# A change to a kernel

A Trainium2 kernel in Tile. Each change is traced through the code before it is run; then its result is given, and at the end why.

## The inputs

From the reference program:

~~~python
D_MODEL = 1024
BATCH = 1
SEQ = 1024
DEPTH = 2
N_A = max(1, DEPTH // 2)
N_B = DEPTH - N_A
HGRN_HEADS = 8
HGRN_DK = D_MODEL // HGRN_HEADS
HGRN_DV = D_MODEL // HGRN_HEADS
HGRN_FDIM = HGRN_HEADS * HGRN_DK
HGRN_CHUNK = 16
SB_HEADS = 8
SB_HEAD_DIM = 128
SB_DIM = SB_HEADS * SB_HEAD_DIM
SB_QBLOCK = 128
PEER_HEADS = 4
PEER_NKEYS = 128
PEER_N = PEER_NKEYS * PEER_NKEYS
PEER_DK = 256
PEER_TOPK = 16
PEER_TOKEN_BLOCK = 128
NORM_EPS = 1e-6
kernel_name = 'hgrn2_stickbreak_peer_yoco'
_drawn_inputs = setup_inputs
def setup_inputs(seed: int = 0) -> dict:
    key = jax.random.key(seed)
    ks = jax.random.split(key, 22)
    D = D_MODEL
    def nrm(k, shape, std):
        return jax.random.normal(k, shape, jnp.float32) * std
    return {
        'x': nrm(ks[0], (BATCH, SEQ, D), 1.0),
        'c': nrm(ks[1], (BATCH, D), 1.0),
        'ada_w': nrm(ks[2], (DEPTH, D, 6 * D), 0.5 * D ** -0.5),
        'ada_b': nrm(ks[3], (DEPTH, 6 * D), 0.02),
        'norm_mix_g': 1.0 + nrm(ks[4], (DEPTH, D), 0.02),
        'norm_ffn_g': 1.0 + nrm(ks[5], (DEPTH, D), 0.02),
        'hgrn_w_in': nrm(ks[6], (N_A, D, 2 * HGRN_FDIM + 2 * D), D ** -0.5),
        'hgrn_lb_logits': nrm(ks[7], (N_A + 1, HGRN_FDIM), 0.5),
        'hgrn_onorm_g': 1.0 + nrm(ks[8], (N_A, D), 0.02),
        'hgrn_w_out': nrm(ks[9], (N_A, D, D), D ** -0.5),
        'kv_ada_w': nrm(ks[10], (D, 2 * D), 0.5 * D ** -0.5),
        'kv_ada_b': nrm(ks[11], (2 * D,), 0.02),
        'kv_norm_g': 1.0 + nrm(ks[12], (D,), 0.02),
        'kv_w': nrm(ks[13], (D, 2 * SB_DIM), D ** -0.5),
        'sb_w_q': nrm(ks[14], (N_B, D, SB_DIM), D ** -0.5),
        'sb_w_out': nrm(ks[15], (N_B, SB_DIM, D), SB_DIM ** -0.5),
        'peer_w_q': nrm(ks[16], (DEPTH, D, PEER_HEADS * PEER_DK), D ** -0.5),
        'peer_subkeys': nrm(ks[17], (DEPTH, PEER_HEADS, 2, PEER_NKEYS, PEER_DK // 2), (PEER_DK // 2) ** -0.5),
        'peer_u': nrm(ks[18], (DEPTH, PEER_N, D), D ** -0.5),
        'peer_v': nrm(ks[19], (DEPTH, PEER_N, D), PEER_HEADS ** -0.5),
        'final_norm_g': 1.0 + nrm(ks[20], (D,), 0.02),
    }
def setup_inputs(seed=0):
    import zlib
    import numpy as np
    out = dict(_drawn_inputs(seed))
    spreads = {}
    factors = {'norm_mix_g': 6.387,
     'norm_ffn_g': 37.152,
     'hgrn_lb_logits': 3.934,
     'hgrn_onorm_g': 8.0,
     'kv_ada_b': 6.29,
     'kv_norm_g': 28.028,
     'final_norm_g': 8.099}
    for name, (base, spread) in spreads.items():
        noise = np.random.default_rng([zlib.crc32(name.encode()), seed]).standard_normal(out[name].shape)
        drawn = base * np.exp(spread * noise) if base else spread * noise
        out[name] = __import__('jax').numpy.asarray(drawn.astype(out[name].dtype))
    for name, factor in factors.items():
        out[name] = (out[name] * factor).astype(out[name].dtype)
    return out
~~~

## The kernel

This version passes the check below.

~~~python
import math
from contextlib import ExitStack, nullcontext
import numpy as np
import concourse.bass as bass
import concourse.tile as tile
from concourse import mybir
from concourse.masks import make_identity
from concourse._compat import with_exitstack
F32 = mybir.dt.float32
BF16 = mybir.dt.bfloat16
I32 = mybir.dt.int32
U32 = mybir.dt.uint32
AF = mybir.ActivationFunctionType
ALU = mybir.AluOpType
PSUM = bass.MemoryType.PSUM
DRAM = bass.MemoryType.DRAM
EPS = 1e-6
G0 = [[0, 1], [2, 3, 4], [5, 6, 7]]
G1 = [[0, 1, 2, 3], [4, 5, 6, 7]]
GH, GMAX = 3, 4
TAIL = 2
PRE = 0
FREE = 1
LEAD, RLEAD = 100, 60
NC = 2
NEG = -3.0e38
T0, PERIOD = 305.0, 207.0
W0 = [(5, 230), (250, T0 + 2 * PERIOD - 25), (T0 + 1.8 * PERIOD, T0 + 5 * PERIOD - 60)]
W1 = [(T0 + 4.7 * PERIOD, T0 + 8.2 * PERIOD), (T0 + 7.9 * PERIOD, T0 + 11.8 * PERIOD)]
@with_exitstack
def tile_model(ctx, tc, x, cin, small, ada, w_in, w_out, kvada, kvw, sbq, sbo, wq, subk, tab0, tab1, out):
    nc = tc.nc
    V, S, G, T = nc.vector, nc.scalar, nc.gpsimd, nc.tensor
    cp = ctx.enter_context(tc.tile_pool(name="cp", bufs=1))
    sp = ctx.enter_context(tc.tile_pool(name="sp", bufs=1))
    bp = ctx.enter_context(tc.tile_pool(name="bp", bufs=1))
    pp = ctx.enter_context(tc.tile_pool(name="pp", bufs=1, space=PSUM))
    dp = ctx.enter_context(tc.tile_pool(name="dp", bufs=1, space=DRAM))
    BUFS = dict(wt=4, h=8, T=2, K=2, g=7, hn2=1, hq=2, gs=1, st=1)
    PBUFS = dict(ps=2, pj=2, po=1, pq=1, va=2)
    seq = [0]
    def unit(tag, shape=(128, 1024)):
        seq[0] += 1
        return bp.tile(list(shape), F32, tag=tag, name=f"{tag}_{seq[0]}", bufs=BUFS[tag])
    spare_half = []
    def half_tile():
        if not spare_half:
            t = unit("g", (128, 2048))
            spare_half.extend([t[:, 0:1024], t[:, 1024:2048]])
        return spare_half.pop(0)
    def ktile():
        return unit("K", (128, 4096))
    def group_tile(n=GMAX):
        t = unit("T", (128, 1024 * GMAX))
        spare = [t[:, 1024 * i:1024 * i + 1024] for i in range(n, GMAX)]
        return t[:, 0:1024 * n].rearrange("p (k t) -> p k t", k=8), spare
    def parts(t):
        return [t[:, 1024 * i:1024 * i + 1024] for i in range(4)]
    def at(t):
        tc.cur_priority = int(20 * t) + 10
    def sm(tag, shape, dt=F32, bufs=2):
        seq[0] += 1
        return sp.tile(list(shape), dt, tag=tag, name=f"{tag}_{seq[0]}", bufs=bufs)
    def bank(tag="ps"):
        seq[0] += 1
        return pp.tile([128, 512], F32, tag=tag, name=f"{tag}_{seq[0]}", bufs=PBUFS[tag])
    last = {}
    def after(key):
        return tc.issue_after(last[key]) if key in last else nullcontext()
    def load(dst, ap):
        last["load"] = nc.sync.dma_start(out=dst, in_=ap).ins
    def hold(ap, places):
        if not places:
            return wload(ap)
        t = places.pop(0)
        load(t, ap)
        return t.rearrange("p (k n) -> p k n", k=8)
    def wload(ap, tag="wt", shape=(128, 8, 128)):
        t = unit(tag, shape)
        load(t if len(shape) == 2 else t.rearrange("p k n -> p (k n)"), ap)
        return t
    crow, trow = unit("wt", (128, 1024))[0:1, :], unit("wt", (128, 1024))[0:1, :]
    nc.sync.dma_start(out=crow, in_=cin)
    sml = cp.tile([128, small.shape[1]], F32, name="sml")
    nc.sync.dma_start(out=sml, in_=small)
    adab = sml[:, 8:104]
    nmg, nfg = sml[:, 104:120], sml[:, 120:136]
    kvg, kvb = sml[:, 136:144], sml[:, 144:160]
    fin = sml[:, 184:192]
    ong, lbl = sml[:, 160:168], sml[:, 168:184]
    ident = cp.tile([128, 128], F32, name="ident")
    make_identity(nc, ident)
    anti = cp.tile([128, 128], F32, name="anti")
    G.memset(anti, 0.0)
    G.affine_select(out=anti, in_=anti, compare_op=ALU.not_equal, fill=1.0, base=-127, pattern=[[1, 128]], channel_multiplier=1)
    ones = cp.tile([128, 128], F32, name="ones")
    G.memset(ones, 1.0)
    nhalf = cp.tile([128, GH, 8], F32, name="nhalf")
    G.memset(nhalf, -0.5)
    iota16 = cp.tile([128, 16], F32, name="iota16")
    G.iota(iota16, pattern=[[1, 16]], base=0, channel_multiplier=0, allow_small_or_imprecise_dtypes=True)
    amask = cp.tile([128, 128], I32, name="amask")
    neg = cp.tile([128, 1], F32, name="neg")
    G.memset(neg, -1.0)
    start = cp.tile([128, GH * 8, 16], BF16, name="start")
    G.memset(start, 0.0)
    G.memset(start[:, :, 0:1], 1.0)
    delta = cp.tile([128, 32], F32, name="delta")
    G.memset(delta, 0.0)
    for i in range(4):
        G.affine_select(out=delta, in_=delta, compare_op=ALU.not_equal, fill=1.0, base=-32 * i, pattern=[[-1, 32]], channel_multiplier=1)
    def zero_where(t, pattern, base, cm, op):
        G.affine_select(out=t, in_=t, compare_op=op, fill=0.0, base=base, pattern=pattern, channel_multiplier=cm)
    mk = []
    for lvl in range(3):
        m = sm("qr", [128, 128 * GMAX], bufs=1)[:, 0:128]
        G.memset(m, 1.0)
        if lvl == 0:
            zero_where(m, [[1, 128]], 0, -1, ALU.is_ge)
            v3 = m.rearrange("p (c j) -> p c j", j=16)
            zero_where(v3, [[-16, 8], [0, 16]], 0, 1, ALU.is_ge)
        else:
            B = 16 << (lvl - 1)
            v3 = m.rearrange("p (c two j) -> p c two j", two=2, j=B)
            G.memset(v3[:, :, 0, :], 0.0)
            z = v3[:, :, 1, :]
            n = 128 // (2 * B)
            zero_where(z, [[-2 * B, n], [0, B]], 0, 1, ALU.is_ge)
            zero_where(z, [[2 * B, n], [0, B]], B - 1, -1, ALU.is_ge)
        mi = cp.tile([128, 128], I32, name=f"mk{lvl}")
        V.tensor_copy(mi, m)
        mk.append(mi)
    m = sm("qr", [128, 128 * GMAX], bufs=1)[:, 0:128]
    G.memset(m, 0.0)
    G.affine_select(out=m, in_=m, compare_op=ALU.is_gt, fill=1.0, base=-127, pattern=[[1, 128]], channel_multiplier=1)
    V.tensor_copy(amask, m)
    NSC = 2
    scTs = []
    for i in range(NSC):
        t = cp.tile([128, 128], F32, name=f"scT{i}")
        G.memset(t, 0.0)
        scTs.append(t)
    hts = [unit("h") for _ in range(8)]
    def row_bcast(col, k0, n, tag):
        ps = bank(tag)
        for k in range(n):
            T.transpose(ps[:, 128 * k:128 * k + 128], col[:, k0 + k:k0 + k + 1].to_broadcast([128, 128]), ident)
        return ps
    S.activation(trow, crow, AF.Tanh, scale=0.5)
    V.scalar_tensor_tensor(crow, trow, 1.0, crow, op0=ALU.add, op1=ALU.mult)
    act_c = unit("hn2")
    for half in range(2):
        c = slice(512 * half, 512 * half + 512)
        ps = bank()
        T.matmul(ps, lhsT=ones[0:1, :], rhs=crow[:, c], start=True, stop=True)
        S.activation(act_c[:, c], ps, AF.Copy, scale=0.5)
    lb = cp.tile([128, 8], F32, name="lb")
    fb = cp.tile([128, 8], F32, name="fb")
    fa = cp.tile([128, 8], F32, name="fa")
    onh = cp.tile([128, 8], F32, name="onh")
    V.tensor_sub(lb, lbl[:, 0:8], lbl[:, 8:16])
    S.activation(lb, lb, AF.Sigmoid)
    V.tensor_scalar(out=fb, in0=lb, scalar1=-0.5, scalar2=0.5, op0=ALU.mult, op1=ALU.add)
    V.tensor_scalar(out=fa, in0=lb, scalar1=0.5, scalar2=0.5, op0=ALU.mult, op1=ALU.add)
    V.tensor_scalar_mul(onh, ong, 0.5)
    modc = [cp.tile([128, 48], F32, name=f"modc{l}") for l in range(2)]
    modk = cp.tile([128, 16], F32, name="modk")
    def mod_cols(dst, src_ap, n, bias, tags):
        acc = sm("macc", [128, 16])
        for g in range(n):
            w = tags[g % len(tags)]
            w = half_tile() if isinstance(w, str) else w
            load(w, src_ap[g])
            V.scalar_tensor_tensor(w, w, 1.0, act_c, op0=ALU.mult, op1=ALU.mult, accum_out=acc[:, g:g + 1])
        V.tensor_add(dst[:, 0:n], acc[:, 0:n], bias)
    LATE = ["half"]
    def mod(l, m, tags):
        mod_cols(modc[l][:, 8 * m:8 * m + 8], ada[l, 8 * m:8 * m + 8], 8, adab[:, 48 * l + 8 * m:48 * l + 8 * m + 8], tags)
    def fold_gain(scale, gain):
        V.scalar_tensor_tensor(scale, scale, 1.0, gain, op0=ALU.add, op1=ALU.mult)
    def mods_mix(l, tags):
        mod(l, 0, tags[:8])
        mod(l, 1, tags[-8:])
        fold_gain(modc[l][:, 8:16], nmg[:, 8 * l:8 * l + 8])
    def mods_ffn(l):
        mod(l, 2, LATE)
        mod(l, 3, LATE)
        mod(l, 4, LATE)
        fold_gain(modc[l][:, 32:40], nfg[:, 8 * l:8 * l + 8])
    def mods_out(l):
        mod(l, 5, LATE)
    def rstd_of(src, scratch, tag):
        n = len(scratch)
        ss = sm(f"ss_{tag}", [128, 2])
        for i, t in enumerate(scratch):
            S.activation(t, src[:, 1024 // n * i:1024 // n * (i + 1)], AF.Square, accum_out=ss[:, i:i + 1])
        r = sm(f"rstd_{tag}", [128, 1])
        if n == 2:
            G.tensor_tensor(out=ss[:, 0:1], in0=ss[:, 0:1], in1=ss[:, 1:2], op=ALU.add)
        G.tensor_scalar(out=r, in0=ss[:, 0:1], scalar1=1.0 / 1024, scalar2=EPS, op0=ALU.mult, op1=ALU.add)
        G.tensor_tensor(out=r, in0=r, in1=nhalf[:, 0, 0:1], op=ALU.pow)
        return r
    def normed(h, dst):
        r = rstd_of(h, [dst], "mix")
        S.activation(dst, h, AF.Copy, scale=r)
        return dst
    def normed_blocks(blocks):
        return [normed(hts[b], t) for b, t in zip(blocks, parts(ktile()))]
    def norm_T(hs, dst, scale, shift, rev=False):
        for half in range(2):
            ps = bank()
            for j in range(4):
                k = 4 * half + j
                if rev:
                    T.matmul(ps[:, 128 * j:128 * j + 128], lhsT=hs[:, 128 * k:128 * k + 128], rhs=anti, start=True, stop=True)
                else:
                    T.transpose(ps[:, 128 * j:128 * j + 128], hs[:, 128 * k:128 * k + 128], ident)
            for j in range(4):
                k = 4 * half + j
                src = ps[:, 128 * j:128 * j + 128]
                if j % 2:
                    last["norm"] = S.activation(dst[:, k, :], src, AF.Identity, scale=scale[:, k:k + 1], bias=shift[:, k:k + 1]).ins
                else:
                    V.tensor_scalar(out=dst[:, k, :], in0=src, scalar1=scale[:, k:k + 1], scalar2=shift[:, k:k + 1], op0=ALU.mult, op1=ALU.add)
    def blk(i):
        return slice(128 * i, 128 * i + 128)
    def mix_row(l, half):
        g = unit("gs", (128, 512))
        S.copy(g, row_bcast(modc[l], 16 + 4 * half, 4, "ps"))
        return g
    def mix_out(oT, blocks, w_ap, l, t0, t1):
        n = len(blocks)
        at(t0)
        for half in range(2):
            at(t0 + (t1 - t0) * half / 2)
            gsb = mix_row(l, half)
            ws = [wload(w_ap[4 * half + c]) for c in range(4)]
            for i, b in enumerate(blocks):
                at(t0 + (t1 - t0) * (half * n + i) / (2 * n))
                ps = bank()
                for c in range(4):
                    for k in range(8):
                        T.matmul(ps[:, blk(c)], lhsT=oT[:, k, blk(i)], rhs=ws[c][:, k, :], start=(k == 0), stop=(k == 7))
                V.tensor_tensor(out=ps, in0=gsb, in1=ps, op=ALU.mult)
                hh = hts[b][:, 512 * half:512 * half + 512]
                V.tensor_tensor(out=hh, in0=hh, in1=ps, op=ALU.add)
    state = unit("st", (128, 8, 128))
    G.memset(state, 0.0)
    R = {}
    sc_i = [0]
    def hgrn_group(blocks, t0, t1):
        at(t0)
        d = t1 - t0
        n = len(blocks)
        hT, _ = group_tile(n)
        for b in blocks:
            if b in G0[0]:
                load(hts[b], x[blk(b), :])
            else:
                with tc.issue_after(last["w_in"]):
                    load(hts[b], x[blk(b), :])
        with after("norm0"):
            hss = normed_blocks(blocks)
        for i, hs in enumerate(hss):
            norm_T(hs, hT[:, :, blk(i)], modc[0][:, 8:16], modc[0][:, 0:8])
        oT, spare = group_tile(n)
        last["w_in"] = last["load"]
        r8 = sm("r8", [128, GH, 8])
        for hd in range(8):
            at(t0 + 0.67 * d * hd / 8)
            hgrn_head(n, hd, hT, oT, r8, [])
            if hd == 3:
                gsb = [mix_row(0, 0)]
            if hd % 4 == 3:
                norm_heads(n, hd // 4, oT, r8)
        last["w_in"] = last["load"]
        mix_route(oT, blocks, gsb, spare, t0 + 0.67 * d, t1)
    def mix_route(oT, blocks, gsb, spare, t0, t1):
        n = len(blocks)
        d = t1 - t0
        when = [t0 + d * (0.2 + 0.8 * i / n) for i in range(n)]
        at(t0)
        hT, spare2 = group_tile(n)
        held = spare + spare2 + parts(ktile())
        early_ws = []
        if blocks == G0[0]:
            work = [hts[7 - i] for i in range(n)]
            early_ws = hts[2:6]
        else:
            p = parts(ktile())
            work = p[:n]
            held += hts[blocks[-1] + 1:] + p[n:]
            early_ws = held[8:]
        ws = []
        def part_mix(half, i):
            b = blocks[i]
            ps = bank()
            for c in range(4):
                for k in range(8):
                    T.matmul(ps[:, blk(c)], lhsT=oT[:, k, blk(i)], rhs=ws[c][:, k, :], start=(k == 0), stop=(k == 7))
            V.tensor_tensor(out=ps, in0=gsb[half], in1=ps, op=ALU.mult)
            hh = hts[b][:, 512 * half:512 * half + 512]
            V.tensor_tensor(out=hh, in0=hh, in1=ps, op=ALU.add)
        early = 1 if len(held) >= 8 else n
        for half in range(2):
            at(t0)
            ws[:] = [hold(w_out[4 * half + c], early_ws if half else []) for c in range(4)]
            if half == 0:
                for i in range(n):
                    part_mix(0, i)
                gsb.append(mix_row(0, 1))
        for i in range(early):
            part_mix(1, i)
        wqs = []
        for j in range(8):
            at(when[0])
            wqs.append(hold(wq[0, j], held))
        skt = wload(subk[0])
        last["wq"] = last["load"]
        for i, b in enumerate(blocks):
            if early <= i + 1 < n:
                at(when[i] + 0.1 * d / n)
                part_mix(1, i + 1)
            at(when[i])
            with after("norm") if i else nullcontext():
                hs = normed(hts[b], work[i])
            norm_T(hs, hT[:, :, blk(i)], modc[0][:, 32:40], modc[0][:, 24:32])
            sc = work[i].rearrange("p (j m) -> p j m", j=8)
            for j in range(8):
                ps = bank("pj")
                for k in range(8):
                    T.matmul(ps[:, 0:128], lhsT=wqs[j][:, k, :], rhs=hT[:, k, blk(i)], start=(k == 0), stop=(k == 7))
                qr = sm("qr", [128, 128 * GMAX], bufs=1)
                S.copy(qr[:, 0:128], ps[:, 0:128])
                ps = bank()
                T.matmul(ps[:, 0:128], lhsT=qr[:, 0:128], rhs=skt[:, j, :], start=True, stop=True)
                c = S.copy(sc[:, j], ps[:, 0:128])
                if i == 0 and j == 7:
                    norm7.append(c.ins)
                if i == 0 and j == FREE:
                    last["norm0"] = c.ins
                    norm00.append(c.ins)
            with after("best") if i else nullcontext():
                best_of(0, b, sc)
            best0.append(last["best"])
    def best_of(l, b, sc):
        eg = sm("eg", [128, 2, 64], bufs=GMAX)
        for j in range(8):
            if j % 2 == 0:
                s, ix = sm("s", [128, 2, 16]), sm("ix", [128, 2, 16], U32)
            top16(s[:, j % 2, :], ix[:, j % 2, :], sc[:, j], sc[:, j])
            if j % 2:
                pick(eg, j // 2, s, ix)
        R[l, b] = route(l, b, eg)
    def norm_heads(n, half, oT, r8):
        r = r8[:, 0:n, 4 * half:4 * half + 4]
        V.tensor_scalar(out=r, in0=r, scalar1=1.0 / 128, scalar2=EPS, op0=ALU.mult, op1=ALU.add)
        G.tensor_tensor(out=r, in0=r, in1=nhalf[:, 0:n, 0:4], op=ALU.pow)
        for i in range(n):
            ps = bank()
            for j in range(4):
                T.transpose(ps[:, blk(j)], r8[:, i, 4 * half + j:4 * half + j + 1].to_broadcast([128, 128]), ident)
            o = oT[:, 4 * half:4 * half + 4, blk(i)]
            last["tail"] = V.tensor_tensor(out=o, in0=o, in1=ps.rearrange("p (a t) -> p a t", a=4), op=ALU.mult).ins
    def hgrn_head(n, hd, hT, oT, r8, tags):
        W = 128 * n
        kt = ktile()
        q1, q2, q3, q0, k0, P, kd, k1, vv, k2 = (kt[:, 128 * GH * i:128 * GH * i + W] for i in range(10))
        thq, thf, thg = q1, q2, q3
        fg, kk, k3, kT = k0, k1, P, P
        gt = oT[:, hd, 0:W]
        sq = k2
        for m in range(4):
            w = wload(w_in[hd, m], tags[m] if m < len(tags) else "wt")
            ps = bank("pj")
            pw = ps[:, 0:W]
            if m != 2:
                for k in range(8):
                    T.matmul(pw, lhsT=w[:, k, :], rhs=hT[:, k, 0:W], start=(k == 0), stop=(k == 7))
            else:
                for i in range(n):
                    for k in range(8):
                        T.matmul(ps[:, blk(i)], lhsT=hT[:, k, blk(i)], rhs=w[:, k, :], start=(k == 0), stop=(k == 7))
            if m == 0:
                S.activation(thf, pw, AF.Tanh, scale=0.5)
                S.activation(fg, thf, AF.Identity, scale=fb[:, hd:hd + 1], bias=fa[:, hd:hd + 1])
                V.tensor_scalar_max(fg, fg, lb[:, hd:hd + 1])
                S.activation(kk, fg, AF.Copy, scale=-0.5, bias=0.5)
                V.tensor_tensor_scan(out=P, data0=start[:, 0:8 * n].rearrange("p c j -> p (c j)"), data1=fg, initial=1.0, op0=ALU.max, op1=ALU.mult)
                V.reciprocal(out=kd, in_=P)
                V.tensor_tensor(out=kd, in0=kd, in1=kk, op=ALU.mult)
            elif m == 1:
                S.activation(thq, pw, AF.Tanh, scale=0.5)
                V.scalar_tensor_tensor(q0, thq, 1.0, pw, op0=ALU.add, op1=ALU.mult)
                V.tensor_tensor(out=q0, in0=q0, in1=P, op=ALU.mult)
            elif m == 2:
                S.copy(vv, pw)
            else:
                S.activation(thg, pw, AF.Tanh, scale=0.5)
                V.scalar_tensor_tensor(gt, thg, 1.0, pw, op0=ALU.add, op1=ALU.mult)
        F = sm("F", [128, 6, GH * 8], bufs=1)
        L32, L64, L128 = sm("L32", [128, GH * 4]), sm("L64", [128, GH * 2]), sm("L128", [128, GH])
        Pc = P.rearrange("p (c two j) -> p c two j", two=2, j=16)
        Le, Lo = Pc[:, :, 0, 15], Pc[:, :, 1, 15]
        a32, a64 = (t.rearrange("p (c two) -> p c two", two=2)[:, 0:m] for t, m in ((L32, 2 * n), (L64, n)))
        G.tensor_tensor(out=L32[:, 0:4 * n], in0=Le, in1=Lo, op=ALU.mult)
        G.tensor_tensor(out=L64[:, 0:2 * n], in0=a32[:, :, 0], in1=a32[:, :, 1], op=ALU.mult)
        G.tensor_tensor(out=L128[:, 0:n], in0=a64[:, :, 0], in1=a64[:, :, 1], op=ALU.mult)
        def fac(i, a):
            return F[:, i, 0:8 * n].rearrange("p (m a c) -> p m a c", a=2, c=a)
        f1, g1, f2, g2, f3, g3 = fac(0, 1), fac(3, 1), fac(1, 2), fac(4, 2), fac(2, 4), fac(5, 4)
        f1w, g1w, f2w, g2w = fac(0, 2), fac(3, 2), fac(1, 4), fac(4, 4)
        G.memset(f1[:, :, 0, 0], 1.0)
        G.tensor_copy(f1[:, :, 1, 0], Le)
        G.tensor_copy(g1[:, :, 0, 0], L32[:, 0:4 * n])
        G.tensor_copy(g1[:, :, 1, 0], Lo)
        for t, tw, g, gw, L, m, c in ((f2, f1w, g2, g1w, a32, 2 * n, 2), (f3, f2w, g3, g2w, a64, n, 4)):
            G.tensor_copy(t[:, :, 0, :], tw[:, :, 0, :])
            G.tensor_tensor(out=t[:, :, 1, :], in0=tw[:, :, 1, :], in1=L[:, :, 0:1].to_broadcast([128, m, c]), op=ALU.mult)
            G.tensor_copy(g[:, :, 1, :], gw[:, :, 1, :])
            G.tensor_tensor(out=g[:, :, 0, :], in0=gw[:, :, 0, :], in1=L[:, :, 1:2].to_broadcast([128, m, c]), op=ALU.mult)
        def scaled(eng, o, i, f):
            r = "p (c j) -> p c j"
            eng.tensor_tensor(out=o.rearrange(r, j=16), in0=i.rearrange(r, j=16), in1=f.to_broadcast([128, 8 * n, 16]), op=ALU.mult)
        scaled(V, k0, kd, P.rearrange("p (c j) -> p c j", j=16)[:, :, 15:16])
        scaled(G, q1, q0, F[:, 0, 0:8 * n, None])
        scaled(G, k1, kd, F[:, 3, 0:8 * n, None])
        scaled(G, q2, q0, F[:, 1, 0:8 * n, None])
        scaled(G, k2, kd, F[:, 4, 0:8 * n, None])
        scaled(G, q3, q0, F[:, 2, 0:8 * n, None])
        scaled(G, k3, kd, F[:, 5, 0:8 * n, None])
        pk = bank()
        for i in range(n):
            T.transpose(pk[:, blk(i)], k3[:, blk(i)], ident)
        S.copy(kT, pk[:, 0:W])
        hp = bank("po")
        po, pss = hp[:, 0:384], hp[:, 384:384 + GH]
        for i in range(n):
            c = blk(i)
            c0 = slice(128 * i, 128 * i + 64)
            c1 = slice(128 * i + 64, 128 * i + 128)
            ps = bank()
            T.matmul(ps[:, 0:128], lhsT=kd[:, c], rhs=q0[:, c], start=True, stop=True)
            T.matmul(ps[:, 128:256], lhsT=k0[:, c], rhs=q0[:, c], start=True, stop=True)
            T.matmul(ps[:, 256:384], lhsT=k1[:, c], rhs=q1[:, c], start=True, stop=True)
            T.matmul(ps[0:64, 384:448], lhsT=k2[:, c0], rhs=q2[:, c1], start=True, stop=True)
            sT = scTs[sc_i[0] % NSC]
            sc_i[0] += 1
            for lvl in range(3):
                V.copy_predicated(sT, mk[lvl], ps[:, 128 * lvl:128 * lvl + 128])
            S.copy(sT[0:64, 64:128], ps[0:64, 384:448])
            T.matmul(po[:, c], lhsT=vv[:, c], rhs=sT, start=True, stop=False)
            T.matmul(po[:, c], lhsT=state[:, hd, :], rhs=q3[:, c], start=False, stop=True)
            pst = bank()[:, 0:128]
            T.matmul(pst, lhsT=kT[:, c], rhs=vv[:, c], start=True, stop=True)
            V.scalar_tensor_tensor(state[:, hd, :], state[:, hd, :], L128[:, i:i + 1], pst, op0=ALU.mult, op1=ALU.add)
        S.activation(sq, po[:, 0:W], AF.Square)
        V.scalar_tensor_tensor(oT[:, hd, 0:W], po[:, 0:W], onh[:, hd:hd + 1], gt, op0=ALU.mult, op1=ALU.mult)
        for i in range(n):
            T.matmul(pss[:, i:i + 1], lhsT=sq[:, blk(i)], rhs=ones[:, 0:1], start=True, stop=True)
        V.tensor_copy(r8[:, 0:n, hd], pss[:, 0:n])
    norm00, norm7, best0 = [], [], []
    def route_group(l, blocks, t0, t1):
        at(t0)
        n = len(blocks)
        skt = wload(subk[l])
        hT, _ = group_tile()
        for i, hs in enumerate(normed_blocks(blocks)):
            norm_T(hs, hT[:, :, blk(i)], modc[l][:, 32:40], modc[l][:, 24:32])
        t = ktile()
        sc = [t[:, 1024 * i:1024 * i + 1024].rearrange("p (j m) -> p j m", j=8) for i in range(n)]
        for j in range(8):
            at(t0 + 0.4 * (t1 - t0) * j / 8)
            w = wload(wq[l, j])
            ps = bank("pj")
            for k in range(8):
                T.matmul(ps[:, 0:128 * n], lhsT=w[:, k, :], rhs=hT[:, k, 0:128 * n], start=(k == 0), stop=(k == 7))
            qr = sm("qr", [128, 128 * GMAX], bufs=1)
            S.copy(qr[:, 0:128 * n], ps[:, 0:128 * n])
            ps = bank()
            for i in range(n):
                T.matmul(ps[:, blk(i)], lhsT=qr[:, blk(i)], rhs=skt[:, j, :], start=True, stop=True)
            for i in range(n):
                S.copy(sc[i][:, j], ps[:, blk(i)])
        for i, b in enumerate(blocks):
            at(t0 + (t1 - t0) * (0.1 + 0.9 * i / n))
            best_of(l, b, sc[i])
    def top16(val, idx, src, work):
        V.max(out=val[:, 0:8], in_=src)
        V.max_index(out=idx[:, 0:8], in_max=val[:, 0:8], in_values=src)
        V.match_replace(out=work, in_to_replace=val[:, 0:8], in_values=src, imm_value=NEG)
        V.max(out=val[:, 8:16], in_=work)
        V.max_index(out=idx[:, 8:16], in_max=val[:, 8:16], in_values=work)
    def pick(eg, h, s, ix):
        cand = sm("cand", [128, 16, 16], bufs=1)
        V.tensor_tensor(out=cand, in0=s[:, 0, :, None].to_broadcast([128, 16, 16]), in1=s[:, 1, None, :].to_broadcast([128, 16, 16]), op=ALU.add)
        src = cand.rearrange("p a b -> p (a b)")
        flat = sm("flat", [128, 16], U32)
        top16(eg[:, 1, 16 * h:16 * h + 16], flat, src, src)
        ixf, hlf = sm("ixf", [128, 2, 16]), sm("hlf", [128, 2, 16])
        V.tensor_copy(ixf, ix)
        hl = sm("hl", [128, 2, 16], U32)
        V.tensor_scalar(out=hl[:, 0], in0=flat, scalar1=4, op0=ALU.logical_shift_right, scalar2=None)
        V.tensor_scalar(out=hl[:, 1], in0=flat, scalar1=15, op0=ALU.bitwise_and, scalar2=None)
        V.tensor_copy(hlf, hl)
        oh = sm("oh", [128, 2, 16, 16], bufs=1)
        V.tensor_tensor(out=oh, in0=hlf[:, :, :, None].to_broadcast([128, 2, 16, 16]), in1=iota16[:, None, None, :].to_broadcast([128, 2, 16, 16]), op=ALU.is_equal)
        V.tensor_tensor(out=oh, in0=oh, in1=ixf[:, :, None, :].to_broadcast([128, 2, 16, 16]), op=ALU.mult)
        e12 = sm("e12", [128, 2, 16])
        V.tensor_reduce(out=e12, in_=oh, axis=mybir.AxisListType.X, op=ALU.add)
        last["best"] = V.scalar_tensor_tensor(eg[:, 0, 16 * h:16 * h + 16], e12[:, 0], 128.0, e12[:, 1], op0=ALU.mult, op1=ALU.add).ins
    def route(l, b, eg):
        best = eg[:, 1, :].rearrange("p (h k) -> p h k", h=4)
        mx = sm("mx", [128, 4])
        V.tensor_copy(mx, best[:, :, 0])
        V.tensor_tensor(out=best, in0=best, in1=mx[:, :, None].to_broadcast([128, 4, 16]), op=ALU.subtract)
        S.activation(best, best, AF.Exp)
        sm4 = sm("sm4", [128, 4])
        V.tensor_reduce(out=sm4, in_=best, axis=mybir.AxisListType.X, op=ALU.add)
        V.reciprocal(out=sm4, in_=sm4)
        V.tensor_tensor(out=best, in0=best, in1=sm4[:, :, None].to_broadcast([128, 4, 16]), op=ALU.mult)
        return eg
    def spread(l, b):
        eg = R[l, b]
        ps = bank("pq")
        p4 = ps[:, 0:128].rearrange("p (a q i) -> p a q i", a=2, q=4)
        for q in range(4):
            for j in range(4):
                T.matmul(p4[32 * j:32 * j + 32, :, q, :], lhsT=ident[:, 32 * q:32 * q + 32], rhs=eg[:, :, 16 * j:16 * j + 16], start=True, stop=True)
        ev = sm("ev", [128, 4, 16], I32)
        V.tensor_copy(ev, p4[:, 0])
        gt = sm("gt", [128, 4, 16])
        V.tensor_copy(gt, p4[:, 1])
        return ev, gt
    hn2s, hqs, idx, gates, finrow, vas = {}, {}, {}, {}, [], {}
    def full_row(col, t):
        for k in (0, 4):
            S.copy(t[:, 128 * k:128 * k + 512], row_bcast(col, k, 4, "pq"))
        return t
    def quarter_rows(col):
        t = sm("bg", [128, 256], bufs=1)
        for k in (0, 4):
            ps = row_bcast(col, k, 4, "pq")
            for c in (k // 2, k // 2 + 1):
                p = slice(32 * c, 32 * c + 32)
                S.copy(t[p, :], ps[p, 256 * (c % 2):256 * (c % 2) + 256])
        return t
    def peer_input(l, b):
        h = hts[b]
        hn2 = unit("hn2")
        r = rstd_of(h, [hn2], "ffn")
        if l + b:
            for half_ in range(2):
                c = slice(512 * half_, 512 * half_ + 512)
                V.scalar_tensor_tensor(hn2[:, c], h[:, c], r, row_bcast(modc[l], 32 + 4 * half_, 4, "pq"), op0=ALU.mult, op1=ALU.mult)
                V.tensor_tensor(out=hn2[:, c], in0=hn2[:, c], in1=row_bcast(modc[l], 24 + 4 * half_, 4, "pq"), op=ALU.add)
        else:
            S.activation(hn2, h, AF.Copy, scale=r)
            G.tensor_tensor(out=hn2, in0=hn2, in1=first_rows[0], op=ALU.mult)
            G.tensor_tensor(out=hn2, in0=hn2, in1=first_rows[1], op=ALU.add)
        hn2s[l, b] = hn2
    def pos(l, b, i):
        return T0 + PERIOD * (8 * l + b + i / 64) - LEAD
    def peer_start(l, b):
        at(pos(l, b, 0) - RLEAD)
        if l == b == 1:
            finrow.append(full_row(fin, unit("st")))
        peer_input(l, b)
        idx[l, b] = spread(l, b)
    def peer_rep(l, b, q):
        at(pos(l, b, 16 * q) - (20 if q else RLEAD))
        hn2 = hn2s[l, b]
        t = unit("hq")
        for j in range(4):
            S.copy(t[32 * j:32 * j + 32, :], hn2[32 * q:32 * q + 32, :])
        hqs[l, b, q] = t
        if b == q == 0:
            gates[l] = quarter_rows(modc[l][:, 40:48])
    def peer_quarter(l, b, q):
        tab = (tab0, tab1)[l]
        hq = hqs.pop((l, b, q))
        ev, gt = idx[l, b]
        h = hts[b]
        va = bank("va")
        for c in range(0, 16, NC):
            at(pos(l, b, 16 * q + c))
            if c % 4 == 0:
                dg = sm("dg", [128, 4, 32])
                V.tensor_tensor(out=dg, in0=delta[:, None, :].to_broadcast([128, 4, 32]), in1=gt[:, q, c:c + 4, None].to_broadcast([128, 4, 32]), op=ALU.mult)
            hid, wt, sel = sm("hid", [128, NC], bufs=4), sm("w", [128, NC], bufs=3), sm("sel", [128, NC, 32], bufs=3)
            ts = []
            for k in range(NC):
                t = unit("g", (128, 2048))
                G.indirect_dma_start(out=t, out_offset=None, in_=tab, in_offset=bass.IndirectOffsetOnAxis(ap=ev[:, q, c + k:c + k + 1], axis=0))
                u = t[:, 0:1024]
                V.scalar_tensor_tensor(u, u, 1.0, hq, op0=ALU.mult, op1=ALU.mult, accum_out=hid[:, k:k + 1])
                ts.append(t)
            S.activation(wt, hid, AF.Gelu)
            for k in range(NC):
                S.activation(sel[:, k, :], dg[:, c % 4 + k, :], AF.Copy, scale=wt[:, k:k + 1])
            for k in range(NC):
                for m in range(4):
                    T.matmul(va[32 * m:32 * m + 32, 0:256], lhsT=sel[:, k, :], rhs=ts[k][:, 1024 + 256 * m:1280 + 256 * m], start=(c + k == 0), stop=(c + k == 15))
        V.tensor_tensor(out=va[:, 0:256], in0=gates[l], in1=va[:, 0:256], op=ALU.mult)
        for m in range(4):
            hh = h[32 * q:32 * q + 32, 256 * m:256 * m + 256]
            V.tensor_tensor(out=hh, in0=hh, in1=va[32 * m:32 * m + 32, 0:256], op=ALU.add)
        if q == 3 and l == 1:
            r = rstd_of(h, [bank("pq"), bank("pq")], "out")
            V.scalar_tensor_tensor(h, h, r, finrow[0], op0=ALU.mult, op1=ALU.mult)
            nc.sync.dma_start(out=out[blk(b), :], in_=h)
    kD = dp.tile([8, 128, 8, 128], F32, name="kD")
    vD = dp.tile([8, 128, 8, 128], F32, name="vD")
    def attn_group(blocks, t0, t1):
        at(t0)
        d = t1 - t0
        n = len(blocks)
        W = 128 * n
        r0 = 7 - blocks[-1]
        old = slice(r0 + n, 8)
        hs = normed_blocks(blocks)
        hT, _ = group_tile()
        for i in range(n):
            norm_T(hs[i], hT[:, :, blk(i)], modc[1][:, 8:16], modc[1][:, 0:8])
        qT, _ = group_tile()
        for j in range(8):
            at(t0 + d * (0.02 + 0.09 * j / 8))
            w = wload(sbq[j])
            ps = bank("pj")
            for k in range(8):
                T.matmul(ps[:, 0:W], lhsT=w[:, k, :], rhs=hT[:, k, 0:W], start=(k == 0), stop=(k == 7))
            S.copy(qT[:, j, 0:W], ps[:, 0:W])
        hT, _ = group_tile()
        for i in range(n):
            norm_T(hs[i], hT[:, :, blk(n - 1 - i)], modk[:, 8:16], modk[:, 0:8], rev=True)
        for hd in range(8):
            at(t0 + d * (0.12 + 0.58 * hd / 8))
            kt = ktile()
            kh, vh, th, st = parts(kt)
            kh, vh = (t.rearrange("p (a t) -> p a t", a=8) for t in (kh, vh))
            for j, t, spill in ((hd, kh, kD), (8 + hd, vh, vD)):
                w = wload(kvw[j])
                if blocks[0] > 0:
                    nc.sync.dma_start(out=t[:, old, :], in_=spill[hd, :, old, :])
                ps = bank("pj")
                if j < 8:
                    for k in range(8):
                        T.matmul(ps[:, 0:W], lhsT=w[:, k, :], rhs=hT[:, k, 0:W], start=(k == 0), stop=(k == 7))
                else:
                    for i in range(n):
                        for k in range(8):
                            T.matmul(ps[:, blk(i)], lhsT=hT[:, k, blk(i)], rhs=w[:, k, :], start=(k == 0), stop=(k == 7))
                S.copy(t[:, r0:r0 + n, :], ps[:, 0:W].rearrange("p (i t) -> p i t", i=n))
                if blocks[-1] < 7:
                    nc.sync.dma_start(out=spill[hd, :, r0:r0 + n, :], in_=t[:, r0:r0 + n, :])
            for i, b in enumerate(blocks):
                attn_head(b, qT[:, hd, blk(i)], kh, vh, th, st)
        mix_out(qT, blocks, sbo, 1, t0 + 0.7 * d, t0 + 0.8 * d)
        route_group(1, blocks, t0 + 0.8 * d, t1)
    def attn_head(b, qT, kh, vh, th, st):
        n = b + 1
        L = 128 * n
        for h0 in range(0, n, 4):
            m = min(4, n - h0)
            ps = bank("pj")
            i0 = 7 - b + h0
            o = ps[:, 0:128 * m]
            T.matmul(o, lhsT=qT, rhs=kh[:, i0:i0 + m, :].rearrange("p a t -> p (a t)"), start=True, stop=True)
            S.activation(th[:, 128 * h0:128 * (h0 + m)], o, AF.Tanh, scale=0.5 / math.sqrt(128.0))
        V.copy_predicated(th[:, 0:128], amask, neg.to_broadcast([128, 128]))
        V.memset(st[:, 0:1], 1.0)
        V.tensor_scalar(out=st[:, 1:L], in0=th[:, 0:L - 1], scalar1=-0.5, scalar2=0.5, op0=ALU.mult, op1=ALU.add)
        V.tensor_tensor_scan(out=st[:, 1:L], data0=st[:, 1:L], data1=ones[:, 0:1].to_broadcast([128, L - 1]), initial=1.0, op0=ALU.mult, op1=ALU.mult)
        V.scalar_tensor_tensor(th[:, :L], th[:, :L], 1.0, st[:, :L], op0=ALU.add, op1=ALU.mult)
        po = bank("po")
        for h0 in range(0, n, 4):
            m = min(4, n - h0)
            ps = bank()
            for j in range(m):
                T.transpose(ps[:, blk(j)], th[:, blk(h0 + j)], ident)
            S.copy(st[:, 128 * h0:128 * (h0 + m)], ps[:, 0:128 * m])
        for j in range(n):
            T.matmul(po[:, 0:128], lhsT=vh[:, 7 - b + j, :], rhs=st[:, blk(j)], start=(j == 0), stop=(j == n - 1))
        S.activation(qT, po[:, 0:128], AF.Copy, scale=0.5)
    def late_mods():
        mods_out(0)
        mod_cols(modk, kvada, 16, kvb, LATE)
        fold_gain(modk[:, 8:16], kvg)
        mods_mix(1, LATE)
        mod(1, 2, LATE)
        for m in range(3, 6 - TAIL):
            mod(1, m, LATE)
    def tail_mods():
        with after("tail"), after("wq"):
            for m in range(6 - TAIL, 6):
                mod(1, m, LATE)
            fold_gain(modc[1][:, 32:40], nfg[:, 8:16])
    at(0)
    mods_mix(0, ["half"] * 8 + hts[2:] + parts(ktile())[:2])
    at(30)
    mods_ffn(0)
    at(60)
    late_mods()
    for grp, w in zip(G0, W0):
        hgrn_group(grp, *w)
        if grp is G0[0]:
            at(240)
            tail_mods()
    at(200)
    t = unit("g", (128, 2048))
    first_rows = [full_row(modc[0][:, c:c + 8], t[:, 1024 * i:1024 * i + 1024]) for i, c in enumerate((32, 24))]
    order = [(l, b) for l in range(2) for b in range(8)]
    with tc.issue_after(norm00[0]):
        peer_start(*order[0])
    peer_rep(*order[0], 0)
    for n, (l, b) in enumerate(order):
        for q in range(4):
            if q < 3:
                peer_rep(l, b, q + 1)
            elif n < 15:
                peer_start(*order[n + 1])
                peer_rep(*order[n + 1], 0)
            peer_quarter(l, b, q)
        for grp, w in zip(G1, W1):
            if l == 0 and grp[-1] == b:
                attn_group(grp, *w)
def chunked(w):
    k, n = w.shape
    return w.reshape(8, 128, n // 128, 128).transpose(2, 1, 0, 3).reshape(n // 128, 128, 1024)
def chunked_cols(w):
    k, n = w.shape
    return w.T.reshape(n // 128, 128, 1024)
def cols(v):
    return v.reshape(-1, 128).T
def layout(x, c, ada_w, ada_b, norm_mix_g, norm_ffn_g, hgrn_w_in, hgrn_lb_logits, hgrn_onorm_g, hgrn_w_out,
           kv_ada_w, kv_ada_b, kv_norm_g, kv_w, sb_w_q, sb_w_out, peer_w_q, peer_subkeys, peer_u, peer_v, final_norm_g):
    small = np.concatenate([cols(c), cols(ada_b), cols(norm_mix_g), cols(norm_ffn_g), cols(kv_norm_g), cols(kv_ada_b),
                            cols(hgrn_onorm_g), cols(hgrn_lb_logits), cols(final_norm_g)], axis=1)
    win = chunked(hgrn_w_in[0]).reshape(4, 8, 128, 1024)[[1, 0, 2, 3]].transpose(1, 0, 2, 3)
    return [
        x.reshape(1024, 1024), c, small, np.stack([chunked_cols(ada_w[0]), chunked_cols(ada_w[1])]), win, chunked(hgrn_w_out[0]),
        chunked_cols(kv_ada_w), chunked(kv_w), chunked(sb_w_q[0]), chunked(sb_w_out[0]),
        np.stack([chunked(peer_w_q[0]), chunked(peer_w_q[1])]),
        peer_subkeys.transpose(0, 4, 1, 2, 3).reshape(2, 128, 1024),
        np.concatenate([peer_u[0], peer_v[0]], axis=1), np.concatenate([peer_u[1], peer_v[1]], axis=1),
    ]
_NAMES = ["x", "c", "small", "ada", "w_in", "w_out", "kvada", "kvw", "sbq", "sbo", "wq", "subk", "tab0", "tab1"]
def build(nc, arrs):
    import concourse.tile as _tile
    feed, args = {}, []
    def put(name, a):
        a = np.ascontiguousarray(a)
        feed[f"in_{name}_dram"] = a
        return nc.dram_tensor(f"in_{name}_dram", a.shape, mybir.dt.from_np(a.dtype), kind="ExternalInput").ap()
    for name, a in zip(_NAMES, arrs):
        if isinstance(a, tuple):
            args.append(tuple(put(f"{name}{i}", p) for i, p in enumerate(a)))
        else:
            args.append(put(name, a))
    args.append(nc.dram_tensor("out_0_dram", (1024, 1024), F32, kind="ExternalOutput").ap())
    with _tile.TileContext(nc, schedule_with_timeline_sim=True) as tc:
        tile_model(tc, *args)
    return feed
def kernel(**inputs):
    import concourse.bacc as _bacc
    from concourse.bass_utils import run_bass_kernel_spmd as _run
    arrs = layout(**{k: np.asarray(v) for k, v in inputs.items()})
    nc = _bacc.Bacc("TRN2", target_bir_lowering=False, num_devices=1)
    feed = build(nc, arrs)
    r = _run(nc, [feed], core_ids=[0])
    return r.results[0]["out_0_dram"].reshape(1, 1024, 1024)
~~~

## The check

Each version is built for the chip and then run in the instruction-level simulator with its race detector on. The run must end, and the outputs must be finite and agree with the reference within bounds. A version can fail by a data race, a semaphore race, a deadlock, NaN or inf, wrong values, a read of memory that it has not written, or a refusal by the build. The simulator fills memory that was never written with NaN and refuses most reads of bytes that still belong to an earlier tile. Tile gives a tile its slot at its first write; tiles of one tag take their slots in the order in which the code first writes them, while other ready work may be reordered; a deadlock over slots is found when the kernel is built.

## Change 1, to the kernel above

~~~diff
--- before.py
+++ after.py
@@ -16,8 +16,8 @@
 DRAM = bass.MemoryType.DRAM
 EPS = 1e-6
 G0 = [[0, 1], [2, 3, 4], [5, 6, 7]]
-G1 = [[0, 1, 2, 3], [4, 5, 6, 7]]
-GH, GMAX = 3, 4
+G1 = [[0, 1, 2], [3, 4, 5], [6, 7]]
+GH, GMAX = 3, 3
 TAIL = 2
 PRE = 0
 FREE = 1
@@ -26,7 +26,7 @@
 NEG = -3.0e38
 T0, PERIOD = 305.0, 207.0
 W0 = [(5, 230), (250, T0 + 2 * PERIOD - 25), (T0 + 1.8 * PERIOD, T0 + 5 * PERIOD - 60)]
-W1 = [(T0 + 4.7 * PERIOD, T0 + 8.2 * PERIOD), (T0 + 7.9 * PERIOD, T0 + 11.8 * PERIOD)]
+W1 = [(T0 + 4.7 * PERIOD, T0 + 7.7 * PERIOD), (T0 + 7.2 * PERIOD, T0 + 10.7 * PERIOD), (T0 + 9.7 * PERIOD, T0 + 13.6 * PERIOD)]
 @with_exitstack
 def tile_model(ctx, tc, x, cin, small, ada, w_in, w_out, kvada, kvw, sbq, sbo, wq, subk, tab0, tab1, out):
     nc = tc.nc
@@ -36,7 +36,7 @@
     bp = ctx.enter_context(tc.tile_pool(name="bp", bufs=1))
     pp = ctx.enter_context(tc.tile_pool(name="pp", bufs=1, space=PSUM))
     dp = ctx.enter_context(tc.tile_pool(name="dp", bufs=1, space=DRAM))
-    BUFS = dict(wt=4, h=8, T=2, K=2, g=7, hn2=1, hq=2, gs=1, st=1)
+    BUFS = dict(wt=4, h=8, T=2, K=3, g=6, hn2=1, hq=2, gs=1, st=1)
     PBUFS = dict(ps=2, pj=2, po=1, pq=1, va=2)
     seq = [0]
     def unit(tag, shape=(128, 1024)):
@@ -344,7 +344,7 @@
                 best_of(0, b, sc)
             best0.append(last["best"])
     def best_of(l, b, sc):
-        eg = sm("eg", [128, 2, 64], bufs=GMAX)
+        eg = sm("eg", [128, 2, 64], bufs=4)
         for j in range(8):
             if j % 2 == 0:
                 s, ix = sm("s", [128, 2, 16]), sm("ix", [128, 2, 16], U32)
~~~

### Trace

1. The hunks in order.
   - `G1` becomes three groups, [0,1,2], [3,4,5], [6,7], and `GMAX` goes from 4 to 3. This touches tag `T` (4096 to 3072 columns), tag `qr` (512 to 384), the spare list in `group_tile`, and its default `n`.
   - `W1` gets three windows, which are priorities only.
   - `BUFS`: `K` goes from 2 to 3 and `g` from 7 to 6. `wt=4` stays.
   - `eg` gets `bufs=4`, which is the old `GMAX` value.

2. Space per partition: `T` loses 2 x 4096 = 8192 bytes, `g` loses 8192, `K` gains 16384, and `qr` loses 512. The net is -512 bytes, and `eg` is unchanged. Growth is negative, so this closes.

3. Do the new attention groups cover K and V?
   - [0,1,2]: `r0 = 7 - 2 = 5`, so rows 5:8 are written and spilled.
   - [3,4,5]: `r0 = 2`, `old = 5:8` is read back, and 2:5 is written and spilled.
   - [6,7]: `r0 = 0`, `old = 2:8` is read back, and 0:2 is written.
   - Every row read was spilled by an earlier group under `spill[hd, :, r0:r0 + n, :]`.
   - `grp[-1] == b` fires at b = 2, 5, 7. Closed.

4. Do the shapes fit? With n = 3, `t[:, 0:3072]` split by k=8 gives 384 columns, which holds three blocks. With n = 2, `group_tile()` also gives 384 and columns 0:256 are used. `qr[:, 0:128 * n]` is at most 384. The masks take `[:, 0:128]`. Closed.

5. `GMAX` also feeds `spare = [... for i in range(n, GMAX)]`, which `mix_route` consumes. First HGRN group, blocks [0,1], n = 2: one spare from each of two tiles plus four K parts makes `held` 6 long (8 before).
   - `early = 1 if len(held) >= 8 else n` gives 2, so both half-1 mixes precede routing.
   - The half-1 weights sit in `hts[2:6]`.
   - The eight `wq` chunks take 6 held places and 2 `wt`, and `skt` takes a third `wt`. Nothing is blocked.

6. Third HGRN group, blocks [5,6,7]: `held` = 0 + 0 + 4 + 0 (`hts[8:]`) + 1 (`p[3:]`) = 5, so `early = 3`. All half-1 mixes come before the `wq` loads, so the four `wt` slots can come free. Then 3 `wq` chunks and `skt` use exactly four. The routing loop writes no further `wt`. Closed.

7. Second HGRN group, blocks [2,3,4], n = 3: `range(3, 3)` is empty for both tiles. `held` = 4 K parts, then `held += hts[blocks[-1] + 1:] + p[n:]` adds `hts[5]`, `hts[6]`, `hts[7]` and `p[3]`, making 8.
   - `early_ws = held[8:]` is empty (two places before).
   - `early` is 1, since 8 >= 8.

8. The `wt` slots in that group: half 0 loads four `wt`, read by `part_mix(0, 0..2)` and then free. For half 1, `hold(w_out[4 + c], [])` falls into `wload`, so `ws[0..3]` occupy all four slots. `part_mix(1, 0)` runs before routing. The eight `wq` chunks use all eight held places. Then `skt = wload(subk[0])` asks for a fifth `wt`.

9. When does a slot come free for `skt`? In the loop, i = 0 calls `part_mix(1, 1)` and i = 1 calls `part_mix(1, 2)`. Each reads every `ws[c]`, so no half-1 slot is released before `part_mix(1, 2)` has done its matmuls. In code order that follows all of block 2's scoring.

10. Can the scheduler lift `part_mix(1, 2)` above block 2's scoring?
    - Its data are ready: `oT` is complete and its `ws` are loaded.
    - Its output is `ps = bank()`, tag `ps`.
    - Block 2's scoring at i = 0 first writes earlier `ps` tiles with `T.matmul(ps[:, 0:128], lhsT=qr[:, 0:128], rhs=skt[:, j, :], ...)`.
    - Tiles of one tag are first written in code order, so the bank of `part_mix(1, 2)` cannot be first written until those matmuls have gone.
    - Those matmuls need `skt`.

11. The cycle is therefore: `skt` load -> a `wt` slot -> release after `part_mix(1, 2)` -> its `ps` tile -> the earlier `ps` tiles of i = 0 -> `skt`. Before the change, two half-1 weights sat in `held[8:]`, two `wt` were taken, and `skt` had a free slot. The extra K buffer does not help, because `mix_route` still takes four parts per `ktile()` and `wt` remains 4.

12. Remaining places: `peer_quarter` keeps two `g` tiles per step, and six slots suffice for that. Three-block `route_group` holds `skt` plus rotating `w` in four `wt`. Up to four `eg` tiles may live while groups hold at most three blocks. No earlier fault appears.

13. The finding is a slot cycle in the second HGRN group. It rests on counts rather than timing, so it holds on every schedule that keeps first-write order. The forecast is a deadlock over slots, found when the kernel is built and before any values exist.

Verdict before the run: it deadlocks (chance of passing: 4 in 100).

### Result

The version deadlocked.

~~~text
DeadlockException: Deadlock detected!
Tile F_863_5079 (needed by I-5086, InstMemset from kernel.py::413) is waiting for a slot of tag 'F' of pool 'sp' (bufs=1); all of that tag's slots are held by F_842_4925.
Tile wt_613_3869 (needed by I-3870, InstDMACopy from kernel.py::71) is waiting for a slot of tag 'wt' of pool 'bp' (bufs=4); all of that tag's slots are held by wt_608_3818, wt_609_3820, wt_610_3822, wt_611_3824.
Tile hn2_1774_9708 (needed by I-9710, InstActivation from kernel.py::196) is waiting for a slot of tag 'hn2' of pool 'bp' (bufs=1); all of that tag's slots are held by hn2_1580_8813.
Tile qr_623_3953 (needed by I-3954, InstTensorCopy from kernel.py::334) is waiting for a slot of tag 'qr' of pool 'sp' (bufs=1); all of that tag's slots are held by qr_620_3939.
Tile pj_628_3972 (needed by I-3973, InstMatmult from kernel.py::332) is waiting for a slot of tag 'pj' of pool 'pp' (bufs=2); all of that tag's slots are held by pj_622_3944, pj_625_3958.
Tile hq_1682_9286 (needed by I-9287, InstTensorCopy from kernel.py::575) is waiting for a slot of tag 'hq' of pool 'bp' (bufs=2); all of that tag's slots are held by hq_1590_8864, hq_1636_9075.
If the tiles on a line above must be live at the same time, raise bufs= for their tag or give some of them another tag.
  line 769, in kernel: feed = build(nc, arrs)
  line 761, in build: with _tile.TileContext(nc, schedule_with_timeline_sim=True) as tc:
~~~

## Trying a fix

Steps 7 to 11 found it: `wt_613_3869` is `skt`; its four holders, `wt_608_3818` to `wt_611_3824`, are the half-1 `ws`. `qr_620_3939` waits for `skt`, blocking `qr_623_3953`. Exactly eight held places must give `early = n`, so those slots come free first.

~~~diff
--- before.py
+++ after.py
@@ -302,5 +302,5 @@
             hh = hts[b][:, 512 * half:512 * half + 512]
             V.tensor_tensor(out=hh, in0=hh, in1=ps, op=ALU.add)
-        early = 1 if len(held) >= 8 else n
+        early = 1 if len(held) > 8 else n
         for half in range(2):
             at(t0)
~~~

With eight places, all three half-1 mixes precede routing, so four `wt` slots come free without `skt`; the eight `wq` chunks take the held places and `skt` one slot. Groups one and three, with 6 and 5 places, already have `early = n`. No space is added. The remaining risk is a fault this deadlock hid in the three attention groups: their four `eg` slots wait only for spreads that do not need the waiting routes, so passing is likely. Chance of passing: 85 in 100.

The patched version passed the check.

The run confirms that the build's deadlock is gone and the outputs agree; the patched version was not run on a chip. The patch cures the fault. "must give `early = n`" is too strong: a fifth `wt` slot or more held places could also give `skt` a slot, space permitting. With counts 6, 8 and 5 every group now takes `early = n`, so the second group no longer writes its last two half-1 mixes inside the routing loop.

## Why change 1 failed

The rule comes from the statement of the check: tiles of one tag are first written in code order, so a mix written after scoring cannot take its `ps` bank before it. In the kernel that passed first, the second group's count was 4 + 2 + 3 + 1 = 10, which left two half-1 chunks outside `wt` and a slot for `skt`. At exactly eight, `early = 1` has no such slack.

On a chip. The build stops while the instructions are being ordered, so no program exists and nothing reaches a chip.

The trace in hindsight. The trace's forecast was right, and by the real cause. Steps 7 to 11 decided it and hold. The message shows the `qr` and `pj` queues stuck behind the same scoring as well, which the trace did not need. The recounts in steps 5, 6 and 7 hold. The result of change 1 does not test the attention groups in steps 3 and 4, since the build stopped; the patched version, with the same grouping, passed.

To carry over. When a constant that sizes a tile also sets how many spare places other loads borrow, recount those places for every group, and check the equality case of any threshold on the count against the slots left in the fallback tag.
